# A change to a kernel

A Trainium2 kernel in raw Bass. Each change is traced through the code before it is run; then its result is given, and at the end why.

## The inputs

From the reference program:

~~~python
D_MODEL = 1024
BATCH = 1
SEQ = 512
DEPTH = 1
HEAD_DIM = 64
RET_HEADS = 8
DSA_HEADS = 8
RET_WIDTH = RET_HEADS * HEAD_DIM
DSA_WIDTH = DSA_HEADS * HEAD_DIM
MIX_WIDTH = RET_WIDTH + DSA_WIDTH
IDX_HEADS = 8
IDX_DIM = 64
TOPK_MAX = 256
RET_CHUNK = 128
Q_BLOCK = 128
D_FF = 2816
CONV_WIDTH = 3
ROPE_THETA = 10000.0
EPS = 1e-6
IN_SIZES = (RET_WIDTH, RET_WIDTH, RET_WIDTH, RET_WIDTH,
            DSA_WIDTH, HEAD_DIM, HEAD_DIM,
            IDX_HEADS * IDX_DIM, IDX_DIM, IDX_HEADS)
IN_WIDTH = 4 * RET_WIDTH + DSA_WIDTH + 2 * HEAD_DIM + IDX_HEADS * IDX_DIM + IDX_DIM + IDX_HEADS
DEPTH_2 = 2
N_A_LAYERS = DEPTH_2 // 2
N_B_LAYERS = DEPTH_2 - N_A_LAYERS
HGRN_EXPAND = 128
HGRN_HEADS = D_MODEL // HGRN_EXPAND
HGRN_DK = HGRN_EXPAND
HGRN_DV = D_MODEL // HGRN_HEADS
HGRN_D_KEY = HGRN_HEADS * HGRN_DK
HGRN_D_VAL = HGRN_HEADS * HGRN_DV
HGRN_CHUNK = 64
NSA_HEADS = 16
NSA_KV_HEADS = 4
NSA_GROUP = NSA_HEADS // NSA_KV_HEADS
N_BRANCH = 3
CMP_BLOCK = 32
def setup_inputs(seed=0):
    out = dict(first_inputs(seed))
    for name, value in second_inputs(seed + 1).items():
        if name != "x":
            out[name + "_2"] = value
    return out
def setup_inputs(seed=0):
    import zlib
    import numpy as np
    out = dict(_drawn_inputs(seed))
    spreads = {}
    factors = {'mix_norm_post': 3.308,
     'ffn_norm_pre': 3.174,
     'ffn_norm_post': 4.669,
     'conv_b': 6.691,
     'ada_b_2': 3.399,
     'norm_mix_2': 8.0,
     'norm_ffn_2': 8.0,
     'hgrn_out_norm_2': 8.0,
     'kv_ada_b_2': 8.0,
     'kv_norm_2': 27.059,
     'nsa_k_norm_2': 25.988,
     'cmp_pos_2': 30.129,
     'nsa_q_norm_2': 27.963}
    for name, (base, spread) in spreads.items():
        noise = np.random.default_rng([zlib.crc32(name.encode()), seed]).standard_normal(out[name].shape)
        drawn = base * np.exp(spread * noise) if base else spread * noise
        out[name] = __import__('jax').numpy.asarray(drawn.astype(out[name].dtype))
    for name, factor in factors.items():
        out[name] = (out[name] * factor).astype(out[name].dtype)
    return out
~~~

## The kernel

This version passes the check below. Parts that the changes do not touch are left out, as marked.

~~~python
from contextlib import ExitStack
import numpy as np
import concourse.bass as bass
from concourse import mybir
F32 = mybir.dt.float32
F32R = mybir.dt.float32r
I8 = mybir.dt.int8
ALU = mybir.AluOpType
ACT = mybir.ActivationFunctionType
AX = mybir.AxisListType.X
P = 128
S = 512
NT = S // P
D = 1024
KT = D // P
HD = 64
# ... lines 17 to 27 left out
NSA_H, NSA_KV, GROUP = 16, 4, 4
NCMP = 31
RING = 2
SLOT = 4096
# ... lines 32 to 37 left out
def shape_constants():
# ... lines 39 to 42 left out
    rope = np.stack([tok(np.cos(ang)), tok(np.sin(ang)), tok(-np.sin(ang))], axis=1).astype(f)
# ... lines 44 to 60 left out
def build(nc, io, out):
    ctx = ExitStack()
    with ctx:
# ... lines 64 to 68 left out
        h_t = sb("h_t", [P, KT, S])
        arena = sb("arena", [P, 28160])
# ... lines 71 to 95 left out
        qk_norm = sb("qk_norm", [P, 3, HD])
        cmp_norm = sb("cmp_norm", [P, HD])
        stat = sb("stat", [P, 256])
# ... lines 99 to 102 left out
        eps = sb("eps", [P, 1])
        c_act = sb("c_act", [P, KT])
        best = sb("best", [P, 3, 8])
        ident = small[:, 0:128]
        rope_t = small[:, 128:512].rearrange("p (k t d) -> p k t d", k=3, t=NT)
# ... lines 108 to 110 left out
        def carve(sizes):
            at, got = 0, []
            for n in sizes:
                got.append(arena[:, at:at + n])
                at += n
            assert at <= 28160, at
            return got
        bank_full = [sem(f"bank_full{b}") for b in range(8)]
        bank_free = [sem(f"bank_free{b}") for b in range(8)]
        landed = [sem(f"landed{r}") for r in range(2 * RING)]
        names = """ident_in consts_in x_in0 x_in1 x_in2 x_in3 vec_rows_in rows_in out_norm_in cmp_pos_in row_in out_done c_act_done ones_done norm_rms xn_ready
            mod_ready rope_done decayed ret_pv rel_used picked ret_square ret_rms mixed_ready p_ready
# ... lines 123 to 129 stand in the diff
        def plan_bank(key, bank=None, counted=True):
            if bank is None:
                bank = turn[0]
                turn[0] = (bank + 1) % 8
            assert key not in bank_use, key
            bank_use[key] = (bank, bank_fills[bank], bank_frees[bank])
            bank_fills[bank] += counted
            bank_frees[bank] += 1
        FULL, FREE = bank_full, bank_free
        def open_bank(key):
            b, _, free = bank_use[key]
            if free > 0:
                nc.tensor.wait_ge(FREE[b], free)
            return ps[:, b]
        def filled(eng, key):
            b, fill, _ = bank_use[key]
            eng.wait_ge(FULL[b], fill + 1)
            return ps[:, b]
        def full(key):
            return FULL[bank_use[key][0]]
        def free(key):
            return FREE[bank_use[key][0]]
        def evacuated(eng, key):
            b, _, f = bank_use[key]
            eng.wait_ge(FREE[b], f + 1)
        def own_order(eng, own):
            count = [0]
            def step(ins):
                ins.then_inc(own, 1)
                count[0] += 1
            def after(but=0):
                if count[0] > but:
                    eng.wait_ge(own, count[0] - but)
            return step, after
        units, unit_at, slot_dmas = [], {}, [0] * (2 * RING)
        def unit(key, pieces, release, release_first=None):
# ... lines 166 to 170 left out
        def arrived(eng, key, halves=(0, 1)):
# ... lines 172 to 177 left out
        def columns(w, c0, n, at=0, width=None):
# ... lines 179 to 217 left out
        def plan_piece(key, last_bank=None):
# ... lines 219 to 284 left out
        for k, name in enumerate(P1_ORDER):
            loads, at = [], 0
# ... lines 287 to 302 left out
        def p1_piece(w, k, q):
            n = sum(c for _, c in P1[P1_ORDER[k]])
            at = (q // 2) * (SLOT // 2) + (q % 2) * 2 * n
# ... lines 306 to 325 left out
        for key in H_UNITS:
# ... lines 327 to 331 left out
            unit(key, columns(hw, H_COLUMN[name] + u * 512, 512), ("sem", "lo_done", splits[0]), ("sem", "lo_done", splits[0] - 4))
# ... lines 333 to 349 left out
        N_UNITS = [("kvc", 0), ("kvs", 0), ("kvs", 1), ("nq", 0), ("nq", 1), ("nq", 2)]
        N_WIDTH = {key: 512 if key[0] != "nq" else (384, 384, 304)[key[1]] for key in N_UNITS}
        N_PIECES = [(key, k) for key in N_UNITS for k in range(KT)]
        N_LAG = KT + 2
        for key in N_UNITS:
            name, u = key
            for j in range(4):
                plan_bank((name, u, j))
            for k in range(KT):
                plan_piece((key, k), (name, u, 3) if k == KT - 1 else None)
            source = columns(wkv, 0, 512) if name == "kvc" else columns(wkv, 512 + u * 512, 512) if name == "kvs" \
                else columns(wq, u * 384, N_WIDTH[key])
            unit(key, source, ("sem", "lo_done", splits[0]), ("sem", "lo_done", splits[0] - 4))
        def n_piece(w, key, k):
            n = N_WIDTH[key]
# ... lines 365 to 382 stand in the diff
            if 1 <= i <= len(GROUPS):
                plan_bank(("cT", i - 1), 4 + i % 2)
            if i >= 2:
                plan_bank(("cO", i - 2), 6 + i % 2)
        NSA_GROUPS = [(t, kp, br) for t in reversed(range(NT)) for kp in range(2) for br in range(2)]
# ... lines 388 to 393 left out
        tiles4 = lambda a: a.rearrange("p (k n) -> p k n", k=4)
        xn = tiles4(a_xn)
        T1 = {"rq": tiles4(a_rq), "rk": tiles4(a_rk), "aq": tiles4(a_aq), "iq": tiles4(a_iq),
# ... lines 397 to 427 left out
        HQ, HK, HG = [a.rearrange("p (h n) -> p h n", h=HH) for a in (h_q, h_k, h_g)]
# ... lines 429 to 431 left out
        spans = [HG] + [h_d0[:, at:at + n].rearrange("p (h b) -> p h b", h=HH)
                        for at, n in ((0, 2048), (2048, 1024), (3072, 512), (0, 256), (256, 128), (384, 64), (448, 32))]
# ... lines 434 to 436 left out
        def halves(a, c):
            return a.rearrange("p h (b q c) -> p (h b) q c", q=2, c=c)
        def blocks(a, c):
            return a.rearrange("p h (s b q c) -> p (h s) b q c", s=NT, q=2, c=c)
        y2 = tiles4(h_q)
# ... lines 442 to 448 stand in the diff
        win = n_qn[:, 0:3968].rearrange("p (kv r h i) -> p kv r h i", kv=2, r=16, h=4)
        h1 = small2[:, 0:496].rearrange("p (kv n h i) -> p kv n h i", kv=2, n=2, h=4)
        kc_raw = small2[0:NCMP, 496:752]
        kc_tok = small2[0:NCMP, 752:1008].rearrange("p (h d) -> p h d", h=4)
        kc_t = small2[:, 0:256].rearrange("p (c q i) -> p c q i", c=2, q=2)
        vc_diag = n_vc.rearrange("p (h g d) -> p h g d", h=4, g=4)
        w2_sb = n_hkv[:, 3776:4032].rearrange("p (kv n d) -> p kv n d", kv=2, n=2)
        nsa_tok = tiles4(n_xn)
        n_a, n_b, n_o = [n_hkv[:, i * 1024:(i + 1) * 1024].rearrange("p (j n) -> p j n", j=2) for i in range(3)]
        n_l = n_hkv[:, 0:2048].rearrange("p (j n) -> p j n", j=4)
        n_p, n_pt = [n_qn[:, i * 2048:(i + 1) * 2048].rearrange("p (j n) -> p j n", j=4) for i in range(2)]
# ... lines 460 to 468 left out
        vec_at, at = {}, 0
# ... lines 470 to 472 left out
        CONV = 64
# ... lines 474 to 477 left out
        NORM_OUT = {
# ... lines 479 to 496 left out
        def dsa_unit(i):
# ... lines 498 to 500 left out
            return dict(q=T1["aq"][r, h // 2, t * P:(t + 1) * P], k=T1["kk"][r, 0, 0:n], n=n,
                        bias=strip[:, 3 * P:] if t == 0 else sel_bias[t - 1],
                        v=lambda b: av_tok[:, b], slot=h)
        def nsa_unit(i):
            t, kp, br = NSA_GROUPS[i // 8]
            g, ko = (i % 8) // 2, i % 2
            n = (t + 1) * P
            r = rows_of(ko)
            return dict(q=qr_t[r, kp * 4 + g, t * P:(t + 1) * P], k=k_t[r, 2 * br + kp, 0:n], n=n,
                        bias=strip[:, 3 * P - t * P:],
# ... lines 511 to 528 left out
        PARTS, X_DONE, STAGE_DONE = [], {}, []
        for stage in range(6):
            order = [(half, t) for half in range(2) for t in range(NT)]
            PARTS.append(order if stage in HALF_FIRST else sorted(order, key=lambda part: part[1]))
            done = STAGE_DONE[-1] if STAGE_DONE else 0
# ... lines 534 to 547 left out
        def _(sp):
            for t in range(NT):
                sp.dma_start(x_tok[:, t], io["x"][0, t * P:(t + 1) * P, :]).then_inc(s[f"x_in{t}"], 16)
            def load_constants():
# ... lines 552 to 561 left out
                sp.dma_start(small[:, P:], io["c_small"][:, P:]).then_inc(s["consts_in"], 16)
                sp.dma_start(mask_rows, io["c_masks"]).then_inc(s["consts_in"], 16)
                sp.dma_start(out_norm[:, :], io["hgrn_out_norm_2"][0].partition_broadcast(P)).then_inc(s["out_norm_in"], 16)
                sp.dma_start(qk_norm[:, 0, :], io["nsa_q_norm_2"][0].partition_broadcast(P)).then_inc(s["cmp_pos_in"], 16)
                sp.dma_start(qk_norm[:, 1, :], io["nsa_k_norm_2"][1].partition_broadcast(P)).then_inc(s["cmp_pos_in"], 16)
                sp.dma_start(qk_norm[:, 2, :], io["nsa_k_norm_2"][2].partition_broadcast(P)).then_inc(s["cmp_pos_in"], 16)
                sp.dma_start(cmp_norm[:, :], io["nsa_k_norm_2"][0].partition_broadcast(P)).then_inc(s["cmp_pos_in"], 16)
            for n, (pieces, _) in enumerate(units):
                if n == 1:
                    load_constants()
                for h in range(2):
# ... lines 573 to 578 left out
                    for dst, src in pieces[h]:
                        sp.dma_start(dst(ring[:, n % RING]), src).then_inc(landed[2 * (n % RING) + h], 16)
        @block.gpsimd
        def _(pool):
# ... lines 583 to 585 left out
            def load_row(src, i, n):
                pool.dma_start(row[:, i, :], src.partition_broadcast(P)).then_inc(s["row_in"], 16)
# ... lines 588 to 611 left out
            load_gate(1)
            pool.wait_ge(s["out_norm_in"], 16)
            for u in range(2):
                for t in range(NT):
                    evacuated(pool, ("hg", u, t))
                    w = sg_tok[:, t, u * 512:(u + 1) * 512].rearrange("p (h d) -> p h d", h=4)
# ... lines 618 to 635 stand in the diff
                t, kp, br = NSA_GROUPS[i]
                evacuated(pool, ("nsa", "B", i))
                if i >= 1:
                    pool.wait_ge(s["nsa_added"], i)
                w = nsa_tok[:, t, kp * 512:(kp + 1) * 512]
                g.tensor_tensor(w, w, n_tmp[:, i % 2], ALU.add).then_inc(s["nsa_added"], 1)
        @block.scalar
        def _(act):
# ... lines 644 to 648 left out
            for name, r in VEC_ROWS:
                src = io[name]
                src = src.rearrange("a (k p) -> (a k) p", p=P) if len(src.shape) == 2 else src.rearrange("(k p) -> k p", p=P)
                act.dma_start(vec_rows[vec_at[name]:vec_at[name] + r, :], src).then_inc(s["vec_rows_in"], 16)
# ... lines 653 to 656 left out
            def x_rms(i, t):
# ... lines 658 to 661 left out
                a.activation(stat[:, 4 + t:5 + t], stat[:, t:t + 1], ACT.Sqrt, scale=1.0 / D, bias=eps[:, :]).then_inc(s["norm_rms"], 1)
            def x_half_square(i, t, half):
                x_part_ready(i - 1, t, half)
                f = slice(half * HALF, (half + 1) * HALF)
                at = (0, 28)[half] + t
# ... lines 667 to 673 left out
            def y_square(stage, t, half):
                p = filled(act, part_key(stage, half, t))
                at = (16, 28)[half] + t
# ... lines 677 to 719 left out
            def norm_out(i):
                if i in MIXER_NORM:
                    if i:
                        act.wait_ge(s["mod_ready"], MOD_READY[NORM_MOD[i]])
                    _, gain, shift = NORM_OUT[i][0]
                    for kt in range(KT):
# ... lines 726 to 728 left out
                        a.activation(ada_acc[:, kt % 2], p, ACT.Identity, scale=gain[:, kt:kt + 1],
                                     bias=0.0 if shift is None else shift[:, kt:kt + 1]).then_inc(free(("xT", i, kt)), 1)
                    return
                if i in FFN_NORM:
                    if i >= 2:
                        act.wait_ge(s["mod_ready"], MOD_READY[NORM_MOD[i]])
                    _, gain, shift = NORM_OUT[i][0]
                    for kt in range(KT):
# ... lines 737 to 739 left out
                        a.activation(ftmp[:, kt % 4], p, ACT.Identity, scale=gain[:, kt:kt + 1],
                                     bias=0.0 if shift is None else shift[:, kt:kt + 1]).then_inc(free(("xT", i, kt)), 1)
# ... lines 742 to 774 left out
            def up_first(i, u):
                for q in range(4):
                    buf = ftmp[:, 4 * (u % 2) + q]
                    if i == 0:
# ... lines 779 to 784 left out
                        a.activation(buf, p, ACT.Identity, scale=vec[:, CONV + 88 + n:CONV + 89 + n],
                                     bias=vec[:, CONV + 132 + n:CONV + 133 + n]).then_inc(s["conv_pre"], 1)
# ... lines 787 to 831 left out
            def attention(name, after_t):
                unit_of, n_units, (L, PB, PT, OT), base = ATT[name]
                for i in range(n_units + 8):
                    if i < n_units:
# ... lines 836 to 841 left out
                        a.activation(PB[:, i % 4, 0:u["n"]], L[:, i % 4, 0:u["n"]], ACT.Exp, scale=-1.0,
                                     bias=neg_max[:, i % 8:i % 8 + 1],
# ... lines 844 to 865 left out
            def p1_out(k, t):
                name = P1_ORDER[k]
                if name == "rv" or name == "rg":
                    p = filled(act, (name, t))
                    dst, f = (rv_tok, ACT.Copy) if name == "rv" else (rg_tok, ACT.Silu)
# ... lines 871 to 927 left out
            def h_result(key, k):
                name, u = key
                if name != "hf":
                    if k < 4:
                        p = filled(act, (name, u, k))
                        dst = {"hq": HQ[:, 4 * u + k], "hg": sg_tok[:, k, u * 512:(u + 1) * 512],
# ... lines 934 to 946 left out
                elif k == 3:
                    after()
                    a.activation(fa, fe, ACT.Ln, bias=1.0).then_inc(s["f_abs"], 1)
# ... lines 950 to 970 left out
            for i in range(HH + 3):
                if i < HH:
# ... lines 973 to 975 left out
                    a.activation(far[:, i % 4, 256:768], p, ACT.Copy).then_inc(free(("far", i, 1)), 1)
                if 1 <= i <= HH:
                    ho_squares(i - 1)
                if i >= 3:
                    p = filled(act, ("mix2", "T", i - 3))
                    a.activation(x_hi[:, i - 3], p, ACT.Copy).then_inc(s["out_hi"], 1)
# ... lines 982 to 990 left out
            def n_result(key, k):
# ... lines 992 to 995 left out
                if name == "kvs":
                    a.activation(v_nsa[:, k, u], p[:, 256:512], ACT.Copy).then_inc(s["kvraw"], 1)
                    a.activation(raw[:, k, 16 + 4 * u:20 + 4 * u], p[:, 0:256].rearrange("p (h d) -> p h d", h=4), ACT.Copy)\
                        .then_inc(free((name, u, k)), 1)
                    return
                n = 6 if u < 2 else 4
                ins = a.activation(raw[:, k, 6 * u:6 * u + n], p[:, 0:n * HD].rearrange("p (h d) -> p h d", h=n), ACT.Copy)
# ... lines 1003 to 1032 stand in the diff
                    if i >= 2:
                        filled(act, ("cT", i - 2))
                    a.activation(cp[:, i % 2, :, 0:NCMP], cl[:, i % 2], ACT.Exp, scale=SCALE).then_inc(s["cmp_p"], 1)
                if i >= 1:
                    if i >= 3:
                        filled(act, ("cO", i - 3))
                    p = filled(act, ("cT", i - 1))
                    a.activation(cpt[:, (i - 1) % 2], p[:, 0:256].rearrange("p (q n) -> p q n", q=2), ACT.Copy)\
# ... lines 1041 to 1052 left out
        def _(dve):
# ... lines 1054 to 1056 left out
            def bcast(ap, shape):
                return ap.broadcast_to(shape)
            def x_normed(i, t):
# ... lines 1060 to 1062 left out
                v.tensor_scalar(XN[i][:, t], x_tok[:, t], stat[:, 8 + t:9 + t], None, ALU.mult).then_inc(s["xn_ready"], 1)
# ... lines 1064 to 1066 left out
            def norm(i):
# ... lines 1068 to 1080 left out
                if i in FFN_NORM:
                    for kt in range(KT):
                        evacuated(dve, ("xT", i, kt))
                        v.tensor_copy(x_hi[:, kt], ftmp[:, kt % 4]).then_inc(s["whole_done"], 1)
                        dve.wait_ge(s["whole_done"], KT * FFN_NORM[i] + kt + 1)
                        v.tensor_tensor(x_lo[:, kt], ftmp[:, kt % 4], x_hi[:, kt].bitcast(F32), ALU.subtract)\
                            .then_inc(s["x_split"], 1)
# ... lines 1088 to 1252 left out
                v.tensor_tensor(to[:, n % depth, 0:width], src, hi[:, n % depth, 0:width].bitcast(F32), ALU.subtract).then_inc(s["lo_done"], 1)
# ... lines 1254 to 1320 left out
                v.tensor_tensor(lo, hid[:, k], hi.bitcast(F32), ALU.subtract).then_inc(s["x_split"], 1)
            def rope(src, t, a, b, heads, read=None):
                cos, sin, nsin = [rope_t[:, i, t] for i in range(3)]
                sv = src.rearrange("p (h q d) -> p h q d", h=heads, q=2)
                av = a.rearrange("p (h q d) -> p h q d", h=heads, q=2)
                bv = b.rearrange("p (h q d) -> p h q d", h=heads, q=2)
                step(v.tensor_tensor(av, sv, bcast(cos.unsqueeze(1).unsqueeze(1), [P, heads, 2, HD // 2]), ALU.mult))
                step(v.tensor_tensor(bv[:, :, 0], sv[:, :, 1], bcast(nsin.unsqueeze(1), [P, heads, HD // 2]), ALU.mult))
                ins = v.tensor_tensor(bv[:, :, 1], sv[:, :, 0], bcast(sin.unsqueeze(1), [P, heads, HD // 2]), ALU.mult)
                if read is None:
                    step(ins)
                else:
                    ins.then_inc(free(read), 1)
                    evacuated(dve, read)
                after()
# ... lines 1336 to 1340 left out
                v.tensor_reduce(stat[:, 32 + 24 * t + h0:32 + n + 24 * t + h0], sq, AX, ALU.add).then_inc(s["raw_done"], 1)
# ... lines 1342 to 1525 left out
            for i in range(HH + 3):
# ... lines 1527 to 1531 left out
                if 1 <= i <= HH:
# ... lines 1533 to 1541 left out
                    v.tensor_tensor(w, w, bcast(r.unsqueeze(2), [P, NT, P]), ALU.mult).then_inc(free(("ho", h)), 1)
# ... lines 1543 to 1553 left out
            def cmp_window(j):
                p = filled(dve, ("kvc", 0, j))
                for q in range(2):
                    for par in range(2):
                        d = slice(64 * par, 64 * par + 64)
                        w = p[64 * q:64 * q + 64, :]
                        src = bass.AP(w.tensor, w.offset + par, [w.ap[0], [2, 16], [16, NCMP]])
# ... lines 1561 to 1566 left out
            def n_result(key, k):
# ... lines 1568 to 1570 left out
                if name == "kvc":
                    cmp_window(k)
                    return
                evacuated(dve, (name, u, k))
                if name == "kvs":
                    if u == 1:
# ... lines 1577 to 1582 stand in the diff
                if g < KT:
# ... lines 1584 to 1651 stand in the diff
                    L = cl[:, i % 2]
                    if i >= 2:
                        dve.wait_ge(s["cmp_p"], i - 1)
                    p = filled(dve, ("cS", i))
                    v.tensor_tensor(L.rearrange("p (q g) c -> p g q c", q=2), p.rearrange("p (g q c) -> p g q c", g=4, q=2)[:, :, :, 0:NCMP],
                                    bcast(cmp_bias[:, t].unsqueeze(1).unsqueeze(1), [P, 4, 2, NCMP]), ALU.add).then_inc(free(("cS", i)), 1)
                    evacuated(dve, ("cS", i))
                    step(v.tensor_reduce(fac[:, 32:40], L, AX, ALU.max))
                    after()
                    v.tensor_tensor(L, L, bcast(fac[:, 32:40].unsqueeze(2), [P, 8, NCMP]), ALU.subtract).then_inc(s["cmp_l"], 1)
                if 1 <= i <= len(GROUPS):
                    t, kp = GROUPS[i - 1]
# ... lines 1664 to 1671 left out
                if i >= 2:
                    t, kp = GROUPS[i - 2]
# ... lines 1674 to 1681 left out
            def nsa_finish(g, base):
                t, kp, br = NSA_GROUPS[g]
# ... lines 1684 to 1701 left out
        def _(pe):
            mm = nc.tensor.matmul
            tr = nc.tensor.transpose
# ... lines 1705 to 1982 left out
            for i in range(HH + 3):
                if i < HH:
# ... lines 1985 to 1992 left out
                    mm(b[:, P:2 * P], K[:, 2], Q[:, 3], start=True, stop=True).then_inc(full(("far", h, 0)), 1)
# ... lines 1994 to 1997 left out
                    mm(b[:, 3 * P:4 * P], K[:, 1], q8[:, h], start=True, stop=True).then_inc(full(("far", h, 1)), 1)
                if 1 <= i <= HH:
# ... lines 2000 to 2010 left out
                    ins.then_inc(full(("ho", h)), 1)
# ... lines 2012 to 2020 left out
            for key, k in N_PIECES:
                name, u = key
                n = split_at[(key, k)]
                pe.wait_ge(s["lo_done"], n + 1)
                pe.wait_ge(s["x4_split"], (KT if name == "nq" else 0) + k + 1)
# ... lines 2026 to 2030 left out
                for j in range(4):
                    if k == 0:
                        bs[j] = open_bank((name, u, j))
                    c = slice(j * P, (j + 1) * P)
                    for w, x, first, last in ((hi, xh, True, False), (lo, xh, False, False), (hi, xl, False, True)):
                        start, stop = first and k == 0, last and k == KT - 1
                        if name == "kvc":
                            ins = mm(bs[j], w[:, c], x[:, k], start=start, stop=stop)
                        else:
                            ins = mm(bs[j][:, 0:m], x[:, k, c], w, start=start, stop=stop)
                    if k == KT - 1:
                        ins.then_inc(full((name, u, j)), 1)
                if k < KT - 1:
                    ins.then_inc(s["piece_done"], 1)
# ... lines 2045 to 2092 stand in the diff
                    t, kp = GROUPS[i]
                    b = open_bank(("cS", i))
                    for g in range(4):
                        ins = mm(b[:, g * P:(g + 1) * P], qn_t[:, kp * 4 + g, t * P:(t + 1) * P],
                                 kc_t[:, kp].rearrange("p q i -> p (q i)"), start=True, stop=True)
                    ins.then_inc(full(("cS", i)), 1)
                if 1 <= i <= len(GROUPS):
                    pe.wait_ge(s["cmp_p"], i)
                    pe.wait_ge(s["keys_zero"], 1)
                    b = open_bank(("cT", i - 1))
                    for q in range(2):
                        ins = tr(b[:, q * P:(q + 1) * P], cp[:, (i - 1) % 2, 4 * q:4 * q + 4, :].rearrange("p g c -> p (g c)"), ident)
                    ins.then_inc(full(("cT", i - 1)), 1)
                if i >= 2:
                    t, kp = GROUPS[i - 2]
# ... lines 2108 to 2112 left out
                    ins.then_inc(full(("cO", i - 2)), 1)
# ... lines 2114 to 2120 left out
def kernel(**inputs):
# ... lines 2122 to 2127 left out
    for name, a in given.items():
        arrays[f"in_{name}"] = a
        io[name] = nc.dram_tensor(f"in_{name}", a.shape, mybir.dt.from_np(a.dtype), kind="ExternalInput").ap()
# ... lines 2131 to 2134 left out
~~~

## The check

Each version is built for the chip and then run in the instruction-level simulator with its race detector on. The run must end, and the outputs must be finite and agree with the reference within bounds. A version can fail by a data race, a semaphore race, a deadlock, NaN or inf, wrong values, a read of memory that it has not written, or a refusal by the build. The simulator fills memory that was never written with NaN and refuses most reads of bytes that still belong to an earlier tile.

## Change 1, to the kernel above

~~~diff
--- before.py
+++ after.py
@@ -123,7 +123,7 @@
             pv_done y_rms y_sq act_step dve_step hid_gate hid_done sg_done f_abs f_done logf_done k_done
             q_scaled k_scaled far_scaled ho_gated ho_rms cmp_sq cmp_rms cmp_tok cmp_l cmp_p raw_done
             raw_rms raw_norm rope2_done nsa_added u_done e_done conv_pre kvraw w2_in
-            gained whole_done hi_done lo_done piece_done x_split hid_hi acc_done gate_row_in0 gate_row_in1
+            tables_done whole_done hi_done lo_done piece_done x_split hid_hi acc_done gate_row_in0 gate_row_in1
             acc_half zero_done keys_zero k_shifted rk_shifted x0_hi x0_split kv_staged x4_hi x4_split out_hi cmp_zero x_ready_v""".split()
         s = {n: sem(n) for n in names}
         bank_use, bank_fills, bank_frees, turn = {}, [0] * 8, [0] * 8, [0]
@@ -365,18 +365,22 @@
             at = (k // 4) * (SLOT // 2) + (k % 4) * n
             return w[:, at:at + n]
         w1 = io["cmp_w1_2"]
+        Q_CHUNKS = [(t, j) for t in reversed(range(NT)) for j in range(2)]
+        PREP = [("cmp1", 0, 0), ("q", 0), ("cmp1", 0, 1), ("q", 1), ("cmp1", 1, 0), ("q", 2), ("cmp1", 1, 1), ("q", 3), ("cmp2",),
+                ("q", 4), ("q", 5), ("cmpT",), ("q", 6), ("q", 7)]
+        for t in range(NT):
+            plan_bank(("kT", t))
+        for step in PREP:
+            if step[0] == "q":
+                plan_bank(("nT", step[1], 0))
+                plan_bank(("nT", step[1], 1))
+            else:
+                plan_bank(step if len(step) > 1 else step[0])
         for kv in range(2):
-            for j in range(2):
-                plan_bank(("cmp1", kv, j))
             unit(("cmp1", kv), [[(lambda sl, h=h: sl[:, h * 2048:(h + 1) * 2048].rearrange("p (r n) -> p r n", r=8),
                                   w1[kv, h * 1024:(h + 1) * 1024, :].rearrange("(r p) n -> p r n", p=P))] for h in range(2)],
                  ("bank", ("cmp1", kv, 1)))
-        plan_bank("cmp2")
-        plan_bank("cmpT")
-        for t in range(NT):
-            for j in range(5):
-                plan_bank(("nT", t, j))
-        GROUPS = [(t, kp) for t in range(NT) for kp in range(2)]
+        GROUPS = [(t, kp) for t in reversed(range(NT)) for kp in range(2)]
         for i in range(len(GROUPS) + 2):
             if i < len(GROUPS):
                 plan_bank(("cS", i), i % 4)
@@ -442,7 +446,9 @@
         (n_xn, n_raw, n_qn, n_qr, n_v, n_k, n_vc, n_hkv) = carve([4096, 6144, 4096, 4096, 2048, 2048, 1024, 4096])
         q_stage = n_qr.rearrange("p (k n) -> p k n", k=KT)
         raw = n_raw.rearrange("p (t h d) -> p t h d", t=NT, h=24)
-        qn_t = n_qn.rearrange("p (k n) -> p k n", k=8)
+        qn_t = h_t
+        ko = tiles4(n_xn[:, 0:2048])
+        rope_g = n_xn[:, 2048:3584].rearrange("p (j t n) -> p j t n", j=3, t=NT)
         qr_t = n_qr.rearrange("p (k n) -> p k n", k=8)
         k_t = tiles4(n_k)
         v_nsa = n_v.rearrange("p (t b n) -> p t b n", t=NT, b=2)
@@ -618,18 +624,21 @@
                     g.tensor_tensor(w, w, out_norm[:, :].unsqueeze(1).broadcast_to([P, 4, P]), ALU.mult).then_inc(s["sg_done"], 1)
             load_gate(2)
             load_gate(3)
+            evacuated(pool, ("kvs", 1, NT - 1))
+            pool.wait_ge(s["consts_in"], 32)
+            pool.wait_ge(s["cmp_pos_in"], 64)
+            for j in range(3):
+                gain = qk_norm[:, j, :].rearrange("p (q d) -> p q d", q=2)
+                cos, sin, nsin = [rope_t[:, i] for i in range(3)]
+                for q in range(2):
+                    g.tensor_tensor(rope_g[:, j, :, 32 * q:32 * q + 32], cos, gain[:, q:q + 1].broadcast_to([P, NT, HD // 2]), ALU.mult)\
+                        .then_inc(s["tables_done"], 1)
+                g.tensor_tensor(rope_g[:, j, :, 64:96], nsin, gain[:, 1:2].broadcast_to([P, NT, HD // 2]), ALU.mult).then_inc(s["tables_done"], 1)
+                g.tensor_tensor(rope_g[:, j, :, 96:128], sin, gain[:, 0:1].broadcast_to([P, NT, HD // 2]), ALU.mult).then_inc(s["tables_done"], 1)
+            g.tensor_tensor(cmp_norm[:, :], cmp_norm[:, :], qk_norm[:, 0, :], ALU.mult).then_inc(s["tables_done"], 1)
             filled(pool, ("nq", 2, NT - 1))
             g.memset(vc_diag[:, :, :, :], 0.0).then_inc(s["cmp_zero"], 1)
-            for t in range(NT):
-                for j in range(3):
-                    i = 3 * t + j
-                    pool.wait_ge(s["raw_norm"], i + 1)
-                    if j < 2:
-                        w = n_a[:, i % 2].rearrange("p (h d) -> p h d", h=8)
-                        g.tensor_tensor(w, w, qk_norm[:, 0:1, :].broadcast_to([P, 8, HD]), ALU.mult).then_inc(s["gained"], 1)
-                    else:
-                        w = n_a[:, i % 2].rearrange("p (k h d) -> p k h d", k=2, h=4)
-                        g.tensor_tensor(w, w, qk_norm[:, 1:3, :].unsqueeze(2).broadcast_to([P, 2, 4, HD]), ALU.mult).then_inc(s["gained"], 1)
+            pool.wait_ge(s["raw_norm"], 2 * len(Q_CHUNKS))
             g.memset(cp[:, :, :, NCMP:32], 0.0).then_inc(s["keys_zero"], 1)
             pool.wait_ge(s["keys_zero"], 1)
             for i in range(len(NSA_GROUPS)):
@@ -1003,30 +1012,40 @@
                 if u == 2:
                     ins = a.activation(gates_e[:, k], p[:, 256:304], ACT.Exp, scale=-1.0)
                 ins.then_inc(free((name, u, k)), 1)
+            def raw_root(done, heads):
+                act.wait_ge(s["raw_done"], done)
+                sums, roots = [stat[:, at:at + 96].rearrange("p (t h) -> p t h", t=NT)[:, :, heads] for at in (32, 128)]
+                a.activation(roots, sums, ACT.Sqrt, scale=1.0 / HD, bias=eps[:, :]).then_inc(s["raw_rms"], 1)
             for g, (key, k) in enumerate(N_PIECES):
                 w = arrived(act, key, (k // 4,))
                 high((key, k), n_piece(w, key, k), w2_hi)
                 if g >= N_LAG:
                     n_result(*N_PIECES[g - N_LAG])
+                if (key, k) == (("nq", 0), 6):
+                    raw_root(NT, slice(16, 24))
             for piece in N_PIECES[-N_LAG:]:
                 n_result(*piece)
             for kv in range(2):
                 act.dma_start(w2_sb[:, kv], io["cmp_w2_2"][kv].rearrange("(n p) d -> p n d", p=P)).then_inc(s["w2_in"], 16)
-            act.wait_ge(s["raw_done"], 4 * NT)
-            a.activation(stat[:, 128:224], stat[:, 32:128], ACT.Sqrt, scale=1.0 / HD, bias=eps[:, :]).then_inc(s["raw_rms"], 1)
-            for kv in range(2):
-                for n in range(2):
-                    p = filled(act, ("cmp1", kv, n))
-                    a.activation(h1[:, kv, n], p[:, 0:4 * NCMP].rearrange("p (h i) -> p h i", h=4), ACT.Silu)\
-                        .then_inc(free(("cmp1", kv, n)), 1)
-            act.wait_ge(s["cmp_sq"], 1)
-            a.activation(stat[0:NCMP, 248:252], stat[0:NCMP, 244:248], ACT.Sqrt, scale=1.0 / HD, bias=eps[0:NCMP, :]).then_inc(s["cmp_rms"], 1)
+            raw_root(4 * NT, slice(0, 16))
             for t in range(NT):
-                for j in (0, 2, 1, 3, 4):
-                    p = filled(act, ("nT", t, j))
-                    dst = [qn_t[:, 0:4], qn_t[:, 4:8], qr_t[:, 0:4], qr_t[:, 4:8], k_t][j]
-                    a.activation(dst[:, :, t * P:(t + 1) * P], p.rearrange("p (k n) -> p k n", k=4), ACT.Copy)\
-                        .then_inc(free(("nT", t, j)), 1)
+                p = filled(act, ("kT", t))
+                a.activation(k_t[:, :, t * P:(t + 1) * P], p.rearrange("p (k n) -> p k n", k=4), ACT.Copy).then_inc(free(("kT", t)), 1)
+            for what in PREP:
+                if what[0] == "cmp1":
+                    p = filled(act, what)
+                    a.activation(h1[:, what[1], what[2]], p[:, 0:4 * NCMP].rearrange("p (h i) -> p h i", h=4), ACT.Silu).then_inc(free(what), 1)
+                if what[0] == "q":
+                    i = what[1]
+                    t, j = Q_CHUNKS[i]
+                    for b, dst in enumerate((qn_t, qr_t)):
+                        p = filled(act, ("nT", i, b))
+                        a.activation(dst[:, 4 * j:4 * j + 4, t * P:(t + 1) * P], p.rearrange("p (k n) -> p k n", k=4), ACT.Copy)\
+                            .then_inc(free(("nT", i, b)), 1)
+                if what == ("q", 4):
+                    act.wait_ge(s["cmp_sq"], 1)
+                    a.activation(stat[0:NCMP, 248:252], stat[0:NCMP, 244:248], ACT.Sqrt, scale=1.0 / HD, bias=eps[0:NCMP, :])\
+                        .then_inc(s["cmp_rms"], 1)
             for i in range(len(GROUPS) + 1):
                 if i < len(GROUPS):
                     act.wait_ge(s["cmp_l"], i + 1)
@@ -1577,6 +1596,29 @@
                         raw_squares(k, 16, 8)
                 else:
                     raw_squares(k, 6 * u, 6 if u < 2 else 4)
+            def raw_scale(done, heads):
+                dve.wait_ge(s["raw_rms"], done)
+                sums, roots = [stat[:, at:at + 96].rearrange("p (t h) -> p t h", t=NT)[:, :, heads] for at in (32, 128)]
+                step(v.reciprocal(sums, roots))
+                after()
+            def rope_gained(src, t, j, a, b, heads):
+                cos = rope_g[:, j, t, 0:64].rearrange("p (q d) -> p q d", q=2)
+                sv, av, bv = [w.rearrange("p (h q d) -> p h q d", h=heads, q=2) for w in (src, a, b)]
+                step(v.tensor_tensor(av, sv, bcast(cos.unsqueeze(1), [P, heads, 2, HD // 2]), ALU.mult))
+                step(v.tensor_tensor(bv[:, :, 0], sv[:, :, 1], bcast(rope_g[:, j, t:t + 1, 64:96], [P, heads, HD // 2]), ALU.mult))
+                step(v.tensor_tensor(bv[:, :, 1], sv[:, :, 0], bcast(rope_g[:, j, t:t + 1, 96:128], [P, heads, HD // 2]), ALU.mult))
+            def k_chunk(t):
+                a, b = n_a[:, t % 2], n_b[:, t % 2]
+                step(v.tensor_tensor(a.rearrange("p (h d) -> p h d", h=8), raw[:, t, 16:24, :],
+                                     bcast(stat[:, 48 + 24 * t:56 + 24 * t].unsqueeze(2), [P, 8, HD]), ALU.mult))
+                after()
+                dve.wait_ge(s["tables_done"], 13)
+                for j in range(2):
+                    f = slice(256 * j, 256 * j + 256)
+                    rope_gained(a[:, f], t, 1 + j, b[:, f], ko[:, t, f], 4)
+                after()
+                v.tensor_tensor(ko[:, t], b, ko[:, t], ALU.add).then_inc(s["rope2_done"], 1)
+            K_CHUNK_AT = {(("nq", 0), 7): 0, (("nq", 1), 1): 1, (("nq", 1), 7): 2, (("nq", 2), 1): 3}
             for g, (key, k) in enumerate(N_PIECES):
                 w = arrived(dve, key, (k // 4,))
                 low((key, k), n_piece(w, key, k), w2_lo, w2_hi)
@@ -1584,68 +1626,73 @@
                     split_q(g)
                 if g >= N_LAG:
                     n_result(*N_PIECES[g - N_LAG])
+                if (key, k) in K_CHUNK_AT:
+                    if K_CHUNK_AT[key, k] == 0:
+                        raw_scale(1, slice(16, 24))
+                    k_chunk(K_CHUNK_AT[key, k])
             for piece in N_PIECES[-N_LAG:]:
                 n_result(*piece)
             step(v.tensor_scalar(gates_e[:, :, :], gates_e[:, :, :], 1.0, None, ALU.add))
             after()
             step(v.reciprocal(gates[:, :, :], gates_e[:, :, :]))
-            dve.wait_ge(s["raw_rms"], 1)
-            step(v.reciprocal(stat[:, 32:128], stat[:, 128:224]))
-            after()
-            p = filled(dve, "cmp2")
-            step(v.tensor_copy(kc_raw, p[0:NCMP, 0:256]))
-            v.memset(kc_t[:, :, :, :], 0.0).then_inc(s["cmp_zero"], 1)
-            dve.wait_ge(s["cmp_zero"], 2)
-            for gg in range(GROUP):
-                ins = v.tensor_copy(vc_diag[32 * gg:32 * gg + NCMP, :, gg], p[0:NCMP, 256:512].rearrange("p (h d) -> p h d", h=4))
-                if gg < GROUP - 1:
-                    step(ins)
-            ins.then_inc(free("cmp2"), 1)
-            after()
-            step(v.tensor_tensor(kc_tok, kc_raw.rearrange("p (h d) -> p h d", h=4), kc_raw.rearrange("p (h d) -> p h d", h=4), ALU.mult))
-            after()
-            v.tensor_reduce(stat[0:NCMP, 244:248], kc_tok, AX, ALU.add).then_inc(s["cmp_sq"], 1)
-            dve.wait_ge(s["cmp_rms"], 1)
-            step(v.reciprocal(stat[0:NCMP, 252:256], stat[0:NCMP, 248:252]))
-            after()
-            step(v.tensor_tensor(kc_tok, kc_raw.rearrange("p (h d) -> p h d", h=4),
-                                       bcast(stat[0:NCMP, 252:256].unsqueeze(2), [NCMP, 4, HD]), ALU.mult))
-            after()
-            dve.wait_ge(s["cmp_pos_in"], 64)
-            v.tensor_tensor(kc_tok, kc_tok, bcast(cmp_norm[0:NCMP, :].unsqueeze(1), [NCMP, 4, HD]), ALU.mult).then_inc(s["cmp_tok"], 1)
-            p = filled(dve, "cmpT")
-            w = p[:, 0:64].rearrange("p (c i) -> p c i", c=2)[:, :, 0:NCMP]
-            step(v.tensor_copy(kc_t[0:64, :, 0, 0:NCMP], w[0:64]))
-            after()
-            v.tensor_copy(kc_t[64:128, :, 1, 0:NCMP], w[64:128]).then_inc(free("cmpT"), 1)
-            def chunk_norm(i):
-                t, j = i // 3, i % 3
+            raw_scale(2, slice(0, 16))
+            def cmp_sums():
+                p = filled(dve, "cmp2")
+                step(v.tensor_copy(kc_raw, p[0:NCMP, 0:256]))
+                v.memset(kc_t[:, :, :, :], 0.0).then_inc(s["cmp_zero"], 1)
+                dve.wait_ge(s["cmp_zero"], 2)
+                for gg in range(GROUP):
+                    ins = v.tensor_copy(vc_diag[32 * gg:32 * gg + NCMP, :, gg], p[0:NCMP, 256:512].rearrange("p (h d) -> p h d", h=4))
+                    if gg < GROUP - 1:
+                        step(ins)
+                ins.then_inc(free("cmp2"), 1)
+                after()
+                step(v.tensor_tensor(kc_tok, kc_raw.rearrange("p (h d) -> p h d", h=4), kc_raw.rearrange("p (h d) -> p h d", h=4), ALU.mult))
+                after()
+                v.tensor_reduce(stat[0:NCMP, 244:248], kc_tok, AX, ALU.add).then_inc(s["cmp_sq"], 1)
+            def cmp_keys():
+                dve.wait_ge(s["cmp_rms"], 1)
+                step(v.reciprocal(stat[0:NCMP, 252:256], stat[0:NCMP, 248:252]))
+                after()
+                step(v.tensor_tensor(kc_tok, kc_raw.rearrange("p (h d) -> p h d", h=4),
+                                           bcast(stat[0:NCMP, 252:256].unsqueeze(2), [NCMP, 4, HD]), ALU.mult))
+                after()
+                dve.wait_ge(s["cmp_pos_in"], 64)
+                v.tensor_tensor(kc_tok, kc_tok, bcast(cmp_norm[0:NCMP, :].unsqueeze(1), [NCMP, 4, HD]), ALU.mult).then_inc(s["cmp_tok"], 1)
+            def cmp_turned():
+                p = filled(dve, "cmpT")
+                w = p[:, 0:64].rearrange("p (c i) -> p c i", c=2)[:, :, 0:NCMP]
+                step(v.tensor_copy(kc_t[0:64, :, 0, 0:NCMP], w[0:64]))
+                after()
+                v.tensor_copy(kc_t[64:128, :, 1, 0:NCMP], w[64:128]).then_inc(free("cmpT"), 1)
+            def q_norm(i):
+                t, j = Q_CHUNKS[i]
                 if i >= 2:
-                    filled(dve, ("nT", (i - 2) // 3, 2 + (i - 2) % 3))
-                a = n_a[:, i % 2]
-                if j < 2:
-                    for ko in range(2):
-                        src = raw[:, t, 8 * j + 4 * ko:8 * j + 4 * ko + 4, :]
-                        dst = a.rearrange("p (g q d) -> p g q d", g=4, q=2)[:, :, ko]
-                        r = stat[:, 32 + 24 * t + 8 * j + 4 * ko:36 + 24 * t + 8 * j + 4 * ko]
-                        ins = v.tensor_tensor(dst, src, bcast(r.unsqueeze(2), [P, 4, HD]), ALU.mult)
-                        if ko == 0:
-                            step(ins)
-                            after()
-                    ins.then_inc(s["raw_norm"], 1)
-                else:
-                    r = stat[:, 48 + 24 * t:56 + 24 * t]
-                    v.tensor_tensor(a.rearrange("p (h d) -> p h d", h=8), raw[:, t, 16:24, :], bcast(r.unsqueeze(2), [P, 8, HD]),
-                                    ALU.mult).then_inc(s["raw_norm"], 1)
-            chunk_norm(0)
-            for i in range(3 * NT):
-                dve.wait_ge(s["gained"], i + 1)
+                    filled(dve, ("nT", i - 2, 0))
+                a = n_a[:, i % 2].rearrange("p (g q d) -> p g q d", g=4, q=2)
+                for ko_ in range(2):
+                    r = stat[:, 32 + 24 * t + 8 * j + 4 * ko_:36 + 24 * t + 8 * j + 4 * ko_]
+                    v.tensor_tensor(a[:, :, ko_], raw[:, t, 8 * j + 4 * ko_:8 * j + 4 * ko_ + 4, :], bcast(r.unsqueeze(2), [P, 4, HD]), ALU.mult)\
+                        .then_inc(s["raw_norm"], 1)
+            def q_chunk(i):
+                t, j = Q_CHUNKS[i]
+                dve.wait_ge(s["raw_norm"], 2 * i + 2)
                 if i >= 2:
-                    filled(dve, ("nT", (i - 2) // 3, 2 + (i - 2) % 3))
-                rope(n_a[:, i % 2], i // 3, n_b[:, i % 2], n_o[:, i % 2], 8)
-                if i + 1 < 3 * NT:
-                    chunk_norm(i + 1)
+                    filled(dve, ("nT", i - 2, 1))
+                rope_gained(n_a[:, i % 2], t, 0, n_b[:, i % 2], n_o[:, i % 2], 8)
+                if i + 1 < len(Q_CHUNKS):
+                    q_norm(i + 1)
+                after()
                 v.tensor_tensor(n_o[:, i % 2], n_b[:, i % 2], n_o[:, i % 2], ALU.add).then_inc(s["rope2_done"], 1)
+            q_norm(0)
+            for i in range(len(Q_CHUNKS)):
+                q_chunk(i)
+                if i == 4:
+                    cmp_sums()
+                if i == 5:
+                    cmp_keys()
+                if i == 6:
+                    cmp_turned()
             for i in range(len(GROUPS) + 2):
                 if i < len(GROUPS):
                     t, kp = GROUPS[i]
@@ -2045,48 +2092,61 @@
             pe.wait_ge(s["u_done"], 12)
             for j in range(4):
                 evacuated(pe, ("kvc", 0, j))
-            for kv in range(2):
+            for t in range(NT):
+                pe.wait_ge(s["rope2_done"], t + 1)
+                b = open_bank(("kT", t))
+                for c in range(4):
+                    ins = tr(b[:, c * P:(c + 1) * P], ko[:, t, c * P:(c + 1) * P], ident)
+                ins.then_inc(full(("kT", t)), 1)
+            def cmp_first(kv, n):
                 w = arrived(pe, ("cmp1", kv)).rearrange("p (r n) -> p r n", r=16)
+                b = open_bank(("cmp1", kv, n))
+                for r in range(16):
+                    ins = mm(b[:, 0:4 * NCMP], w[:, r, n * P:(n + 1) * P], win[:, kv, r].rearrange("p h i -> p (h i)"),
+                             start=(r == 0), stop=(r == 15))
+                ins.then_inc(full(("cmp1", kv, n)), 1)
+            def cmp_second():
+                for kv in range(2):
+                    for j in range(2):
+                        evacuated(pe, ("cmp1", kv, j))
+                pe.wait_ge(s["w2_in"], 32)
+                b = open_bank("cmp2")
+                for kv in range(2):
+                    for kh in range(NSA_KV):
+                        for n in range(2):
+                            ins = mm(b[0:NCMP, kv * 256 + kh * HD:kv * 256 + (kh + 1) * HD], h1[:, kv, n, kh], w2_sb[:, kv, n, :],
+                                     start=(n == 0), stop=(n == 1))
+                ins.then_inc(full("cmp2"), 1)
+            def cmp_turn():
+                pe.wait_ge(s["cmp_tok"], 1)
+                b = open_bank("cmpT")
+                for c in range(2):
+                    ins = tr(b[:, 32 * c:32 * c + NCMP], kc_tok[:, 2 * c:2 * c + 2, :].rearrange("p h d -> p (h d)"), ident[0:NCMP, 0:NCMP])
+                ins.then_inc(full("cmpT"), 1)
+            def q_turn(i):
+                for n, src in enumerate((n_a, n_o)):
+                    if n == 0:
+                        pe.wait_ge(s["raw_norm"], 2 * i + 2)
+                    else:
+                        pe.wait_ge(s["rope2_done"], NT + i + 1)
+                    b = open_bank(("nT", i, n))
+                    for c in range(4):
+                        ins = tr(b[:, c * P:(c + 1) * P], src[:, i % 2, c * P:(c + 1) * P], ident)
+                    ins.then_inc(full(("nT", i, n)), 1)
+            for what in PREP:
+                if what[0] == "cmp1":
+                    cmp_first(what[1], what[2])
+                elif what[0] == "q":
+                    q_turn(what[1])
+                elif what[0] == "cmp2":
+                    cmp_second()
+                else:
+                    cmp_turn()
+            for t in range(NT):
+                evacuated(pe, ("kT", t))
+            for i in range(len(Q_CHUNKS)):
                 for n in range(2):
-                    b = open_bank(("cmp1", kv, n))
-                    for r in range(16):
-                        ins = mm(b[:, 0:4 * NCMP], w[:, r, n * P:(n + 1) * P], win[:, kv, r].rearrange("p h i -> p (h i)"),
-                                 start=(r == 0), stop=(r == 15))
-                    ins.then_inc(full(("cmp1", kv, n)), 1)
-            for kv in range(2):
-                for j in range(2):
-                    evacuated(pe, ("cmp1", kv, j))
-            pe.wait_ge(s["w2_in"], 32)
-            b = open_bank("cmp2")
-            for kv in range(2):
-                for kh in range(NSA_KV):
-                    for n in range(2):
-                        ins = mm(b[0:NCMP, kv * 256 + kh * HD:kv * 256 + (kh + 1) * HD], h1[:, kv, n, kh], w2_sb[:, kv, n, :],
-                                 start=(n == 0), stop=(n == 1))
-            ins.then_inc(full("cmp2"), 1)
-            pe.wait_ge(s["cmp_tok"], 1)
-            b = open_bank("cmpT")
-            for c in range(2):
-                ins = tr(b[:, 32 * c:32 * c + NCMP], kc_tok[:, 2 * c:2 * c + 2, :].rearrange("p h d -> p (h d)"), ident[0:NCMP, 0:NCMP])
-            ins.then_inc(full("cmpT"), 1)
-            for t in range(NT):
-                for j in range(3):
-                    i = 3 * t + j
-                    if j < 2:
-                        pe.wait_ge(s["gained"], i + 1)
-                        b = open_bank(("nT", t, j))
-                        for c in range(4):
-                            ins = tr(b[:, c * P:(c + 1) * P], n_a[:, i % 2, c * P:(c + 1) * P], ident)
-                        ins.then_inc(full(("nT", t, j)), 1)
-                    pe.wait_ge(s["rope2_done"], i + 1)
-                    key = ("nT", t, 2 + j)
-                    b = open_bank(key)
-                    for c in range(4):
-                        ins = tr(b[:, c * P:(c + 1) * P], n_o[:, i % 2, c * P:(c + 1) * P], ident)
-                    ins.then_inc(full(key), 1)
-            for t in range(NT):
-                for j in range(5):
-                    evacuated(pe, ("nT", t, j))
+                    evacuated(pe, ("nT", i, n))
             evacuated(pe, "cmpT")
             for i in range(len(GROUPS) + 2):
                 if i < len(GROUPS):
~~~

### Trace

1. Hunks in order.
   - Names: `gained` becomes `tables_done`.
   - Planning: `Q_CHUNKS` and `PREP` are new; banks go to `kT` (4), then to `nT`, `cmp1`, `cmp2`, `cmpT` in PREP order; `GROUPS` runs t from 3 down.
   - Views: `qn_t` moves to `h_t`, `ko` is `n_xn[:, 0:2048]`, `rope_g` is `n_xn[:, 2048:3584]`.
   - Pool: builds gain-times-rope tables, scales `cmp_norm`, drops the gain loop, and waits on `raw_norm` before the `cp` memset.
   - ScalarE: `raw_root` twice, `kT` copies, the PREP walk.
   - VectorE: `raw_scale`, `k_chunk` inside the piece loop, then `q_norm`/`q_chunk` with the compressed-key steps between.
   - TensorE: `kT` transposes, the PREP walk, the evacuation waits.

2. Shapes of the tables. `rope_g` has 3*4*128 = 1536 columns, exactly 2048:3584. `cos` is [P,4,32] and `gain[:, q:q+1]` is [P,1,32], broadcast to [P,4,32]. Columns 0:64 hold cos times both gain halves. Columns 64:96 hold nsin*gain[1], multiplied with `sv[:, :, 1]`; columns 96:128 hold sin*gain[0], multiplied with `sv[:, :, 0]`. That equals rotating the gained vector. Row order cos, sin, -sin matches `shape_constants`. All operands are in SBUF, legal for GpSimd.

3. Is the q gain lost on the compressed path? `n_a` now goes to `qn_t` without gain. Its dot product is with the compressed key, and `cmp_norm` is multiplied by `qk_norm[:, 0, :]`, so the product per dimension is the same. VectorE passes `tables_done` 13 in `k_chunk` before `cmp_keys` reads `cmp_norm`. Increments: 3*(2+1+1)+1 = 13.

4. Can VectorE starve for the tables? Pieces number 48, N_LAG is 10. `("kvs",1)` occupies g=16..23, so its results k=0..3 come at g=26..29. Pool waits for the free of `("kvs",1,3)`, given by ScalarE at g=29. ScalarE runs `raw_root(NT, 16:24)` at nq0,6, which is g=30; VectorE's four `raw_squares(k,16,8)` end at g=29, giving `raw_done` 4. VectorE waits `raw_rms` 1 at g=31. No cycle. The later squares add 12, so 4*NT = 16 is met for the second root. `load_gate(2)` and `load_gate(3)` precede this on Pool; their bodies are left out.

5. Sums and roots. The views `stat[:, at:at+96]` as (t h) with heads 16:24 give 48+24t:56+24t, which `k_chunk` reads. Later squares write heads 0:16 only, and VectorE issues them after `raw_rms` 1. `raw_scale` ends with `after()`. Clean.

6. Are `n_xn` bytes still live at g=29..31? Pool writes 2048:3584 only after the last kvs bank is evacuated, so all kvc and kvs matmuls are complete; VectorE writes `ko` at g=31, after `evacuated(dve, ...)` at g=29. Which buffers the nq matmuls read stands in left-out lines, so nothing is claimed there. The same holds for `n_hkv` 0:2048, now written from g=31, and for `h_t`, written by ScalarE only after a `kT` fill and hence after every nq matmul.

7. `k_chunk` slots. t=2 rewrites `n_a[0]` and `n_b[0]`. Reads of `n_a[0]` closed with `after()` in t=0. The add of t=0 read `n_b[0]` and signalled only `rope2_done`; `k_chunk(1)` then waits on its own later steps, and the Trainium skill has VectorE's queue as strict FIFO, with no start before the pipe empties for a held op. The hazard is write-after-read with waited later instructions in between, not a read of fresh data. `ko[:, t]` is written by steps, then `after()`, then read by the add.

8. Semaphores for q. `q_norm(i)` gives two increments; TensorE and VectorE wait 2i+2. i=0: 2, i=3: 8, i=7: 16; Pool waits 2*8 = 16. `rope2_done`: k gives 4, q_chunk(i) makes 5+i, TensorE waits NT+i+1 = 5+i. At i=7 it is 12.

9. Buffer reuse for q. `q_norm(i+1)` writes the `n_a` slot of i-1 after `filled(("nT", i-1, 0))`, and the rope of i-1 ended with `after()`. `n_o` is guarded by `filled(("nT", i-2, 1))`, which also proves the add of i-2, the last reader of `n_b`, is complete. `raw_norm` 2i+2 is waited before the rope reads `n_a`; `after()` comes before the add.

10. Banks, first one being T mod 8: kT T..T+3, cmp1(0,0) T+4, q0 T+5,T+6, cmp1(0,1) T+7, q1 T,T+1, cmp1(1,0) T+2, q2 T+3,T+4, cmp1(1,1) T+5, q3 T+6,T+7, cmp2 T, q4 T+1,T+2, q5 T+3,T+4, cmpT T+5, q6 T+6,T+7, q7 T,T+1. TensorE opens in this order. Each plan has one fill and one free: ScalarE frees kT, cmp1 and nT; VectorE frees cmp2 and cmpT.

11. Deadlock across the walk? VectorE's `q_chunk(4)` needs nT(2,1) and, through `q_norm(5)`, nT(3,0); both precede cmp2. `cmp_sums` needs cmp2, filled after q3 and the h1 evacuations. ScalarE after q4 waits `cmp_sq`, which VectorE gives right after chunk 4. `q_chunk(5)` needs nT(3,1) and nT(4,0); q4 needs only chunk 4. `cmp_keys` gets `cmp_rms`, gives `cmp_tok`. TensorE does q5, then cmpT; `q_chunk(6)` needs nT(4,1) and nT(5,0), both before cmpT. `cmp_turned` then finds cmpT filled. q7 needs T freed by cmp2, done after chunk 4. It drains.

12. Overlays. `win` in `n_qn` is still read by cmp1 during the q copies; `qn_t` in `h_t` removes that clash, and h_t is [P,8,512], fitting `qn_t[:, 4*j:4*j+4, ...]`. `kc_t` overlaps `h1`; its memset follows `filled(dve, "cmp2")`. `vc_diag` zeroing is covered by `cmp_zero` 2.

13. Start of the groups. TensorE evacuates kT, all nT and cmpT before cS. `nsa_tok` overlays `ko` and `rope_g`; the cmp output follows TensorE fills that come after kT evacuation, and `rope_g` was last read before `after()` in chunk 7. Reversed `GROUPS` is indexed by the same (t, kp) in all printed users; banks depend on i only.

14. Weighing: the riskiest new access is Pool and VectorE writing `n_xn` while nq matmuls run, closed as far as printed by `evacuated(pool, ("kvs", 1, NT - 1))`. Residual risk sits in left-out aliases of `n_hkv` and `h_t`. No fault follows from the printed lines; the forecast is a pass.

Verdict before the run: it passes the check (chance of passing: 79 in 100).

### Result

The version passed the check. It also gave the right result on a Trainium2 chip.

## Why change 1 passed

A near version failed with a data race:

~~~text
RaceCondition: Single-core race (core 0)
WRITE(arena) without proper synchronization with prior op WRITE(arena) which is Activation instruction #832, but this WRITE is only synchronized with Activation instructions through #831.
Prior Instruction I-2828 : ACT Activation wait:S[bank_full3]>=67 out=[dt.float32@arena_set+4864:[[28160, 128], [1, 256]]] in=[dt.float32@ps_set+1536:[[4096, 128], [1, 256]], 0, 1, 0] func=ActivationFunctionType.Copy 
Current Instruction I-716 :  PL Memset out=[dt.float32@arena_set+4639:[[28160, 128], [32, 16]]] mode=Const constant=0  update:S[keys_zero]++1
~~~

From that version to this one:

~~~diff
--- before.py
+++ after.py
@@ -639,4 +639,5 @@
             filled(pool, ("nq", 2, NT - 1))
             g.memset(vc_diag[:, :, :, :], 0.0).then_inc(s["cmp_zero"], 1)
+            pool.wait_ge(s["raw_norm"], 2 * len(Q_CHUNKS))
             g.memset(cp[:, :, :, NCMP:32], 0.0).then_inc(s["keys_zero"], 1)
             pool.wait_ge(s["keys_zero"], 1)
~~~

The weak place is `g.memset(cp[:, :, :, NCMP:32], 0.0)`. The near version's message puts its 16 elements per partition at arena columns 4639, 4671, ..., 5119. The prior write, I-2828, covers 4864 to 5119. `n_raw` begins at 4096, and 4096 + 12*64 = 4864, so I-2828 is the ScalarE copy of `("nq", 2)`, tile 0, into heads 12 to 15 of `raw`. The tail columns of `cp` therefore lie on `raw`.

Without the added line, Pool has only `filled(pool, ("nq", 2, NT - 1))`. That proves the matmul is done, not that ScalarE has emptied the bank or VectorE has read `raw`. Hence "only synchronized with Activation instructions through #831" for a prior write that is #832.

`pool.wait_ge(s["raw_norm"], 2 * len(Q_CHUNKS))` waits for 16, the sum of two increments from each of eight `q_norm` calls. The last chunk is (0, 1), which reads tile 0, heads 8 to 15: columns 4608 to 5119, the ones hit. VectorE reads them after ScalarE's copies, through `raw_rms`, so 16 orders both. In the earlier kernel the gain loop's waits, up to `raw_norm` 12, did this. The rule, that a filled bank is not an evacuated one, comes from the code's semaphores, and the message confirms it.

The trace in hindsight. The forecast was right, but the trace did not reach the main risk. Step 8 recounts the deciding wait, "Pool waits 2*8 = 16", yet no step asks what `cp` overlays; steps 12 and 13 pass over it.

Step 14 goes too far in "closed as far as printed by `evacuated(pool, ("kvs", 1, NT - 1))`": that line covers the kvc and kvs matmuls, as step 6 says, and not all of the nq matmuls.

The other counts recompute: 13 tables, g = 29, 30 and 31, `rope2_done` 12, and the bank walk. Steps 4, 6 and 14 rested partly on left-out lines. The simulator pass settles for its run the doubts over `n_xn`, `n_hkv` and `h_t`; the chip run gave the right result.

To carry over. When a change removes a Pool loop whose waits stood before a memset of an overlaid buffer, check which wait now orders that memset after both the last write and the last read of the old bytes; a wait on a filled PSUM bank does not cover its evacuation.
